# A change to a kernel

A Trainium2 kernel in Tile. Each change is traced through the code before it is run; then its result is given, and at the end why.

## The inputs

From the reference program:

~~~python
D_MODEL = 1024
BATCH = 1
SEQ = 1024
DEPTH = 1
DEC_BATCH = 8
DEC_SEQ = 4
PAST_LEN = 8192
PAGE_SIZE = 128
D_MIX = D_MODEL
D_SSD = D_MIX // 2
SSD_HEAD_DIM = 64
SSD_HEADS = D_SSD // SSD_HEAD_DIM
SSD_GROUPS = 2
SSD_STATE = 128
SSD_CONV_W = 4
SSD_CHUNK = 128
SSD_CONV_DIM = D_SSD + 2 * SSD_GROUPS * SSD_STATE
D_S5 = D_MIX - D_SSD
S5_CH = 16
S5_GROUPS = D_S5 // S5_CH
S5_STATE = 64
S5_DT_MIN = 0.001
S5_DT_MAX = 0.1
SSD_DT_MIN = 0.001
SSD_DT_MAX = 0.1
D_FF = -(-8 * D_MODEL // (3 * 256)) * 256
IN_PROJ = D_SSD + SSD_CONV_DIM + SSD_HEADS + D_S5
N_ADA = 6
EPS = 1e-6
kernel_name = "hymba_ssd_s5_adaln_decode_step"
~~~

The reference program's inputs, by name, type and shape:

~~~text
x_prompt: float32 [1, 1024, 1024]
x_sample: float32 [8, 4, 1024]
c_prompt: float32 [1, 1024]
c_sample: float32 [8, 1024]
state_ssd: float32 [1, 8, 8, 64, 128]
state_conv: float32 [1, 8, 3, 1024]
state_s5_re: float32 [1, 8, 32, 64]
state_s5_im: float32 [1, 8, 32, 64]
w_ada: float32 [1, 1024, 6144]
b_ada: float32 [1, 6144]
norm1_g: float32 [1, 1024]
w_in: float32 [1, 1024, 2056]
conv_w: float32 [1, 4, 1024]
conv_b: float32 [1, 1024]
ssd_dt_bias: float32 [1, 8]
ssd_A_log: float32 [1, 8]
ssd_D: float32 [1, 8]
ssd_norm_g: float32 [1, 512]
s5_A_re: float32 [1, 32, 64]
s5_A_im: float32 [1, 32, 64]
s5_log_step: float32 [1, 32]
s5_B_re: float32 [1, 32, 64, 16]
s5_B_im: float32 [1, 32, 64, 16]
s5_C_re: float32 [1, 32, 16, 64]
s5_C_im: float32 [1, 32, 16, 64]
s5_D: float32 [1, 512]
w_glu: float32 [1, 512, 512]
b_glu: float32 [1, 512]
w_out: float32 [1, 1024, 1024]
norm2_g: float32 [1, 1024]
w_ffn_gate: float32 [1, 1024, 2816]
w_ffn_up: float32 [1, 1024, 2816]
w_ffn_down: float32 [1, 2816, 1024]
w_ada_f: float32 [1024, 2048]
b_ada_f: float32 [2048]
normf_g: float32 [1024]
~~~

## The kernel

This version passes the check below. Parts that the changes do not touch are left out, as marked.

~~~python
import numpy as np
import concourse.bass as bass
from concourse import mybir
F32 = mybir.dt.float32
F32R = mybir.dt.float32r
I32 = mybir.dt.int32
AF = mybir.ActivationFunctionType
ALU = mybir.AluOpType
# ... lines 9 to 16 stand in the diff
               ("mgt", 128), ("dmask", 16), ("same", 8), ("scmask", 64)):
    CST[_n] = (_o, _w)
    _o += _w
    if _n == "msgt":
        CST1 = _o
# ... lines 22 to 34 left out
MAN = {mybir.EngineType.PE}
MAN0 = {mybir.EngineType.PE, mybir.EngineType.DVE, mybir.EngineType.Activation, mybir.EngineType.Pool}
def build(tc, nc, A, O):
    V, S, G, T, SY = nc.vector, nc.scalar, nc.gpsimd, nc.tensor, nc.sync
    mult, add, sub = ALU.mult, ALU.add, ALU.subtract
    uid = [0]
    def nm(p):
        uid[0] += 1
        return f"{p}_{uid[0]}"
    stack = []
    def pool(name, side="left", **k):
        p = tc.tile_pool(name=name, bufs=k.pop("bufs", 1), side=side, **k)
        h = p.__enter__()
        stack.append((name, p))
        return h
    def close(name):
        for i in range(len(stack) - 1, -1, -1):
            if stack[i][0] == name:
                stack.pop(i)[1].__exit__(None, None, None)
                return
    cp = pool("const")
    st = pool("stream")
    ub = pool("ub")
# ... lines 58 to 65 left out
    drp = pool("dram", space=DRAM)
# ... lines 67 to 69 left out
    def dma(o, i):
        if anchor[0] is None:
            return SY.dma_start(o, i)
        with tc.issue_after(anchor[0].ins):
            return SY.dma_start(o, i)
    def tl(p, shape, tag, dt=F32, bufs=1):
        return p.tile(shape, dt, tag=tag, name=nm(tag), bufs=bufs)
    def ps(shape=(128, 512)):
        return phase["pool"].tile(list(shape), F32, tag="ps", name=nm("ps"), bufs=phase["ps"])
    def psm():
        return phase["pool"].tile([128, 512], F32, tag="mm", name=nm("mm"), bufs=phase["mm"])
    def tt(e, o, a, b, op):
        e.tensor_tensor(o, a, b, op)
    def ts(o, a, s1, s2=None, o0=mult, o1=add, e=None):
        if s2 is None:
            (e or V).tensor_scalar(o, a, s1, None, o0)
        else:
            (e or V).tensor_scalar(o, a, s1, s2, o0, o1)
    def stt(o, a, s, b, o0, o1):
        V.scalar_tensor_tensor(o, a, s, b, o0, o1)
    def act(o, a, f, bias=0.0, scale=1.0):
        S.activation(o, a, f, bias=bias, scale=scale)
    def mm(o, l, r, start=True, stop=True):
        T.matmul(o, l, r, start=start, stop=stop)
# ... lines 94 to 97 left out
    C = {n: cst[:, o:o + w] if o < CST1 else cst2[:, o - CST1:o - CST1 + w] for n, (o, w) in CST.items()}
    P = {n: par[:, o:o + w] if o < PAR1 else par2[:, o - PAR1:o - PAR1 + w] for n, (o, w) in PAR.items()}
    ones = tl(cp, [128, 128], "ones")
    V.memset(ones, 1.0)
    ident = C["ident"]
    c1 = tl(cp, [128, 64], "c1")
    cs = tl(cp, [128, 8, 32], "cs")
    mod = tl(cp, [128, 64, 9], "mod")
    def raw_tile():
        return tl(st, [128, 2048], "raw", bufs=2)
    def split_h(raw, h, e, to=None):
        hi, lo = to or [tl(st, [128, 1024], t, F32R, bufs=2) for t in ("wh", "wl")]
        r = raw[:, 1024 * h:1024 * h + 1024]
        act(hi, r, AF.Copy)
        tt(e, lo, r, hi.bitcast(F32), sub)
        return hi, lo
    def split_w(raw, lo_eng):
        return [split_h(raw, h, lo_eng[h] if type(lo_eng) is tuple else lo_eng) for h in range(2)]
    def pair(src, lo_eng=G):
        raw = raw_tile()
        dma(raw, src)
        return split_w(raw, lo_eng)
    def group(o, wk, rk, mid=None):
        n = len(wk)
        for s in range(3):
            for k in range(n):
                if mid and n * s + k in mid:
                    mid[n * s + k]()
                w = wk[k][1 if s == 2 else 0]
                r = rk[k][1 if s == 1 else 0]
                mm(o, w, r, start=(s == 0 and k == 0), stop=(s == 2 and k == n - 1))
    def ada_load(m0, n, p, tag, bufs):
        raw = tl(p, [128, 1024 * n], tag, bufs=bufs).rearrange("p (k c) -> p k c", k=8)
        ld = dma(raw, A["w_ada"][m0 // 2].rearrange("p (k c) -> p k c", c=256)[:, :, 128 * (m0 % 2):128 * (m0 % 2 + n)])
        return raw, ld
    def ada_mm(raw, n, pt="pa"):
        pa = pap.tile([128, 512], F32, tag=pt, name=nm("pa"), bufs=1)
# ... lines 135 to 152 left out
    def ada(m0, n, p, tag, bufs, pt="pa"):
        raw, ld = ada_load(m0, n, p, tag, bufs)
        ada_fin(m0, n, *ada_mm(raw, n, pt))
        return ld
    ada_next = [16]
    def ada_more(n):
        for _ in range(n):
            if ada_next[0] < 64:
                ada(ada_next[0], 1, st, "arw", 1)
                ada_next[0] += 1
    ada_raw = [None]
    ada_open = [None]
    def ada_a():
        m = ada_next[0]
        if ada_raw[0] is not None:
            ada_open[0] = (m, 1) + ada_mm(ada_raw[0], 1)
            m = ada_next[0] = m + 1
        ada_raw[0] = ada_load(m, 1, st, "arw", 1)[0] if m < 64 else None
    def ada_b():
        ada_fin(*ada_open[0])
# ... lines 173 to 182 stand in the diff
        if table:
            act(t, ms, AF.Sqrt)
            V.reciprocal(y, t)
        else:
            V.tensor_scalar(it, ms.bitcast(I32), 1, None, ALU.logical_shift_right)
            yield
            V.tensor_scalar(it, it, -1, 0x5F3759DF, mult, add)
            yield
        for r in (2,) if table else range(3):
# ... lines 192 to 197 left out
    def root_table(src):
        dm = tl(cp, [128, 1], "dm")
        act(dm, src, AF.Square)
        act(dm, dm, AF.Sqrt)
    def nbt(pt="nb"):
        return pap.tile([128, 512], F32, tag=pt, name=nm("nb"), bufs=1)
    def rstd(accs, w, pt, table=False):
        p1, rs, n, steps = rstd_steps(accs, w, pt, table)
        for _ in steps:
            pass
        return p1, rs, n
    def rstd_steps(accs, w, pt, table=False):
        p1 = nbt(pt)
# ... lines 211 to 215 left out
        rs = tl(cp, [128, 4], "rs", bufs=2)[:, 0:n]
        return p1, rs, n, rsqrt_steps(rs, p1[:, 384:384 + 2 * n].rearrange("p (c z) -> p c z", z=2)[:, :, 0], n,
                                      1.0 / 1024, table)
    def spread(p1, rs, n):
        for c in range(n):
            mm(p1[:, 128 * c:128 * c + 128], rs[:, c:c + 1].to_broadcast([128, 128]), ident)
        return p1
    def norm_mod(b, k, d, x, rstd, ia, ib, w):
        wp = w if b < 2 else 256
        stt(d[:, 0:wp], x[:, 0:wp], mod[:, ia + k, 0:1], rstd[:, 0:wp], mult, mult)
        if b == 2:
            a = mod[:, ia + k, 1:9].unsqueeze(2).to_broadcast([128, 8, 4])
            bb = mod[:, ib + k, 1:9].unsqueeze(2).to_broadcast([128, 8, 4])
            dv = d[:, 256:288].rearrange("p (b l) -> p b l", l=4)
# ... lines 230 to 232 left out
    def bias_hl(b, k, d, ib, hi, lo, w, full, e):
        wp = w if b < 2 else 256
# ... lines 235 to 242 left out
    def sq_acc(acc, src, w, first, e, p=None, bufs=2):
# ... lines 244 to 251 left out
    def ub_tiles(b):
        w = BL[b][1]
        return (tl(ub, [128, 8, w], f"uh{b}", F32R), tl(ub, [128, 8, w], f"ul{b}", F32R))
# ... lines 255 to 260 left out
        raw = tl(xp, [128, 2048], "araw", bufs=3).rearrange("p (k c) -> p k c", k=8)
# ... lines 262 to 268 left out
        c0, w = BL[b]
# ... lines 270 to 303 left out
        c0, w = BL[b]
# ... lines 305 to 308 left out
        wp = BL[b][1] if b < 2 else 256
# ... lines 310 to 322 left out
    og = {}
    def u_mm(b, k):
        w = BL[b][1]
        for hh, p in ((0, 0), (0, 2), (1, 0), (1, 2), (0, 1), (1, 1)):
# ... lines 327 to 335 left out
        c0, w = BL[b]
# ... lines 337 to 347 left out
        rs = tl(cp, [128, 9], "rs", bufs=2)[:, 0:3 * n]
# ... lines 349 to 356 left out
        rb = tl(xp, [128, w], f"rb{b}")
        act(rb, PQ[b][:, 0:w], AF.Copy)
        RB.append(rb)
        og[1, b] = ps()
    def warm(n):
        for _ in range(n):
            mm(og[0, 2][:, 0:128], ones, ones)
    def wk8(w):
        return [(w[0][:, 128 * k:128 * k + 128], w[1][:, 128 * k:128 * k + 128]) for k in range(8)]
# ... lines 366 to 371 left out
    U = [ub_tiles(b) for b in range(3)]
    dtraw = tl(cp, [128, 9, 8], "dtraw")
    with tc.manual_schedule(engines=MAN0):
# ... lines 375 to 387 left out
        rs = stat_r(0, 2)
# ... lines 389 to 422 left out
        rs = stat_r(2, 1)
# ... lines 424 to 463 left out
    og = [og[hh, b] for hh in range(2) for b in range(3)]
    ws = pair(A["w_in"][1], V)
# ... lines 466 to 485 left out
    tmp = tl(st, [128, 1024], "arw")
# ... lines 487 to 514 left out
    p1 = nbt("pa")
# ... lines 516 to 529 left out
    ta, tb, tn = s16("ta"), s16("tb"), s16("tn")
# ... lines 531 to 547 left out
    step, mag, th = s16("step"), s16("mag"), s16("th")
# ... lines 549 to 585 left out
    def cmul(e, ore, oim, ar, ai, br, bi, t1, t2, conj=False):
# ... lines 587 to 655 left out
        t0 = 4 * q
# ... lines 657 to 689 left out
        for g2 in range(2):
# ... lines 691 to 696 left out
        ks = tl(s5, [128, 240], "ks")
# ... lines 698 to 719 left out
        t0 = 4 * q
# ... lines 721 to 735 left out
        t1, t2 = tl(s5, sq3, "tp1"), tl(s5, sq3, "tp2")
        g2 = tl(s5, [128, 2, 4, 128], "g2", bufs=2)
# ... lines 738 to 815 left out
        for b, (c0, wd) in enumerate(BL):
# ... lines 817 to 831 left out
    ws = pair(A["w_in"][2], G)
# ... lines 833 to 842 left out
    for i in range(4):
        ws = pair(A["w_in"][4 + i], G)
        for h in range(2):
            xst = conv_tile((4, 5, 6, 7, 0, 1, 2, 3)[2 * i + h], ws[h])
            ada_more(2)
    dma(O["convp"], convp)
    dma(O["convs"], convs)
    close("s5")
# ... lines 851 to 859 stand in the diff
    def z_unit(h, b):
        c0, wd = BL[b]
        o = in_group(ws[h], b)
        act(yT[:, 2 + h, c0:c0 + wd], o[:, 0:wd], AF.Copy)
    ST = {}
    def ct(c, shape, tag, bufs):
        if c == 8:
            return tl(sd, shape, tag + "8")
        return tl(sd, shape, tag, bufs=bufs)
# ... lines 869 to 888 left out
    def ssd_a(c):
# ... lines 890 to 911 left out
        rows = [slice(0, n)] if c < 8 else [slice(32 * j, 32 * j + 32) for j in range(4)]
# ... lines 913 to 1014 left out
    def smp_state(q, js):
# ... lines 1016 to 1018 left out
        for g in range(2):
            for j in js:
                r = slice(32 * j, 32 * j + 32)
                mm(pst[j][:, 256 * g:256 * g + 256], Bm[r, g],
                   s["Xd"][r, 4 * g:4 * g + 4].rearrange("p h q -> p (h q)"))
        for j in js:
# ... lines 1025 to 1051 stand in the diff
    ts(bg2, P["b_glu"], 0.5)
# ... lines 1053 to 1073 stand in the diff
            for i in range(2):
                sq_acc(acc, yT[:, 2 * g + i, c0:c0 + w], w, i == 0, V)
            GN[b].append(acc)
    def gn_stat(b):
        p1 = nbt()
        for g in range(2):
            for c in range(3):
                i = 6 * g + 2 * c
                mm(p1[:, 384 + i:385 + i], GN[b][g][:, 128 * c:128 * c + 128], ones[:, 0:1])
        rs = tl(gl, [128, 6], "grs", bufs=2)
# ... lines 1084 to 1102 stand in the diff
    PG, PV = [G] * 4, [G, V, G, V]
    with tc.manual_schedule(engines=MAN):
        ada_a()
        glu_load(0)
        z_unit(0, 0)
# ... lines 1108 to 1114 left out
        dma(yT[:, 0:2, :], zd.rearrange("m p t -> p m t"))
        smp_load(0)
        ssd_a(1)
        h = ssd_b(0, None)
        ssd_a(8)
        smp_out(0)
# ... lines 1121 to 1126 stand in the diff
        glu_in(0)
        ssd_yd(8)
        h = ssd_b(1, h)
        ssd_a(2)
        ssd_r(3, PV)
        glu_in(1)
        ada_a()
        ada_b()
# ... lines 1135 to 1168 left out
        gn_out(0, 0)
        h = ssd_b(5, h)
        gn_sq(1)
        glus(wg, 2)
        gn_out(0, 1)
        glus(wg, 2)
        ada_a()
        ssd_a(7)
# ... lines 1177 to 1192 stand in the diff
    ada_more(40 - ada_next[0])
    close("sd")
# ... lines 1195 to 1494 stand in the diff
            s5p=(128, 2, 16), s5s=(128, 2, 16, 8))
def pack(I):
    f = np.float32
    I = {k: np.asarray(v) for k, v in I.items()}
    A = {}
    x = np.concatenate([I["x_prompt"][0], I["x_sample"].reshape(32, 1024)], 0)
    A["xT"] = x.T.reshape(8, 128, 1056)
    wa = np.concatenate([I["w_ada"][0], I["w_ada_f"]], 1)
    A["w_ada"] = wa.reshape(8, 128, 32, 256).transpose(2, 1, 0, 3).reshape(32, 128, 2048)
    def tiles(w, kt):
        n = w.shape[1] // 128
        t = w.reshape(kt, 128, n, 128).transpose(2, 1, 0, 3).reshape(n, 128, kt * 128)
        return t
    def pairs(t):
        n = t.shape[0] // 2
        return t.reshape(n, 2, 128, t.shape[2]).transpose(0, 2, 1, 3).reshape(n, 128, -1)
    wi = I["w_in"][0]
    wt = np.concatenate([wi[:, 1544:2056], wi[:, 0:512], wi[:, 1024:1536], wi[:, 512:1024]], 1)
    A["w_in"] = pairs(tiles(wt, 8))
    wd = np.zeros((1024, 32), f)
# ... lines 1515 to 1529 stand in the diff
        a = a.reshape(16, 2, 64, *r)
        return np.moveaxis(a, 0, 2).reshape(128, 16, *r)
    A["s5bc"] = np.stack([gp(I["s5_B_re"][0]), gp(I["s5_B_im"][0]),
                          gp(I["s5_C_re"][0].transpose(0, 2, 1)), gp(I["s5_C_im"][0].transpose(0, 2, 1))], 1)
    A["s5v"] = np.concatenate([gp(I["s5_A_re"][0]), gp(I["s5_A_im"][0]),
                               gp(np.broadcast_to(I["s5_log_step"][0][:, None], (32, 64)))], 1)
    def col(v):
        return v.reshape(-1, 128).T
# ... lines 1538 to 1577 left out
def unpack(R):
    y = R["yT"].reshape(1024, 1056).T
    yp = np.ascontiguousarray(y[:1024]).reshape(1, 1024, 1024)
# ... lines 1581 to 1592 left out
    return tuple(np.ascontiguousarray(a) for a in o)
def kernel(**inputs):
# ... lines 1595 to 1599 left out
    A = {n: nc.dram_tensor(n, a.shape, F32, kind="ExternalInput").ap() for n, a in arrays.items()}
    O = {n: nc.dram_tensor(n, s, F32, kind="ExternalOutput").ap() for n, s in OUTS.items()}
# ... lines 1602 to 1605 left out
~~~

## The check

Each version is built for the chip and then run in the instruction-level simulator with its race detector on. The run must end, and the outputs must be finite and agree with the reference within bounds. A version can fail by a data race, a semaphore race, a deadlock, NaN or inf, wrong values, a read of memory that it has not written, or a refusal by the build. The simulator fills memory that was never written with NaN and refuses most reads of bytes that still belong to an earlier tile. Tile gives a tile its slot at its first write; tiles of one tag take their slots in the order in which the code first writes them, while other ready work may be reordered; a deadlock over slots is found when the kernel is built. The race detector takes semaphore waits and drains, with what follows from them, as order. Queue order serves between TensorE's matmuls and transposes, except in the row-tile case below; on another engine it does not order a compute instruction's write after an earlier compute instruction's read, whatever the distance. It also counts as data races, when nothing orders them, two engines on one PSUM bank and 32-partition quadrant, reads included; two matmuls from different row tiles of one tiling mode into one bank and quadrant; and two Pool instructions in which different Q7 cores both read or both write the same 16 partitions, the cores being counted from each operand's start partition. A wait on an engine's compute instruction covers its earlier compute instructions. Most reads of SBUF or PSUM bytes last written under another tensor's name are refused, padding included.

## Change 1, to the kernel above

~~~diff
--- before.py
+++ after.py
@@ -9,8 +9,8 @@
 PSUM = bass.MemoryType.PSUM
 DRAM = bass.MemoryType.DRAM
 BL = ((0, 384), (384, 384), (768, 288))
-NF = 22
-GROUPS = (4, 4, 4, 3, 3, 4)
+NB = 264
+NP = 11
 CST = {}
 _o = 0
 for _n, _w in (("ident", 128), ("mle", 128), ("sel", 9), ("smq", 2), ("msle", 32), ("msgt", 32),
@@ -173,10 +173,10 @@
     def rsqrt(o, ssq, n, scale, table=False):
         for _ in rsqrt_steps(o, ssq, n, scale, table):
             pass
-    def rsqrt_steps(o, ssq, n, scale, table=False):
-        ms = tl(cp, [128, 9], "rq_m", bufs=2)[:, 0:n]
-        t = tl(cp, [128, 9], "rq_t", bufs=2)[:, 0:n]
-        it = tl(cp, [128, 9], "rq_i", I32, bufs=2)[:, 0:n]
+    def rsqrt_steps(o, ssq, n, scale, table=False, rows=128):
+        ms = tl(cp, [128, 9], "rq_m", bufs=2)[0:rows, 0:n]
+        t = tl(cp, [128, 9], "rq_t", bufs=2)[0:rows, 0:n]
+        it = tl(cp, [128, 9], "rq_i", I32, bufs=2)[0:rows, 0:n]
         ts(ms, ssq, scale, 1e-6, mult, add)
         yield
         y = it.bitcast(F32)
@@ -851,9 +851,9 @@
     close("s5c")
     close("cv")
     psum_phase("2", 2, 4)
-    yp = pool("yp")
+    yp = pool("yp", side="right")
     yT = tl(yp, [128, 4, 1056], "yT")
-    gl = pool("gl")
+    gl = pool("gl", side="right")
     sd = pool("sd", side="right")
     xadv = xad.rearrange("m p t -> p m t")
     ws = pair(A["w_in"][3], G)
@@ -1025,27 +1025,29 @@
             hb = HS.pop(4 * q + j)
             tt(V, hb, hb, pst[j], add)
             dma(O["ssds"][4 * q + j], hb)
-    MX = [ub_tiles(b) for b in range(3)]
-    def natural(gq, b):
-        n = 48 if b < 2 else 32
-        return gq[:, :, 8 + 48 * b:8 + 48 * b + n].rearrange("p i n -> p n i")
+    MXT = {}
+    def mix_tiles():
+        close("ub")
+        mxp = pool("mx")
+        for h in range(2):
+            for k in range(8):
+                for n in range(2):
+                    MXT[h, k, n] = tl(mxp, [128, 528], f"m{h}{k}{n}", F32R)
+        return mxp
+    def mx(h, k, b):
+        return MXT[h, k, b // 2][:, NB * (b % 2):NB * (b % 2) + NB]
     def glu_load(q):
         GQ[q] = tl(gl, [128, 8, 136], "gq")
         dma(GQ[q], ygd[128 * q:128 * q + 128])
     GQ = {}
     def glu_in(q):
         gq = GQ.pop(q)
-        for b in range(3):
-            wp = 384 if b < 2 else 256
-            mh, ml_ = MX[b]
-            parts = [(natural(gq, b), slice(0, wp), 8)]
-            if b == 2:
-                parts.append((gq[:, 0:4, 0:8].rearrange("p l n -> p n l"), slice(256, 288), 4))
-            for src, sl, r in parts:
-                hi = mh[:, q, sl].rearrange("p (n r) -> p n r", r=r)
-                lo = ml_[:, q, sl].rearrange("p (n r) -> p n r", r=r)
-                act(hi, src, AF.Copy)
-                tt(G, lo, src, hi.bitcast(F32), sub)
+        for n, c0, c1, part in ((0, 0, 528, gq[:, :, 8:74]), (1, 0, 496, gq[:, :, 74:136]),
+                                (1, 496, 528, gq[:, 0:4, 0:8])):
+            src = part.rearrange("p i n -> p n i")
+            hi, lo = (MXT[h, q, n][:, c0:c1].rearrange("p (n r) -> p n r", r=src.shape[2]) for h in range(2))
+            act(hi, src, AF.Copy)
+            tt(G, lo, src, hi.bitcast(F32), sub)
         if q < 3:
             glu_load(q + 1)
     bg2 = tl(cp, [128, 4], "bg2")
@@ -1053,21 +1055,20 @@
     def glu_unit(wg, m, b):
         wv = [(wg[m // 2][0][:, 512 * (m % 2) + 128 * k:512 * (m % 2) + 128 * k + 128],
                wg[m // 2][1][:, 512 * (m % 2) + 128 * k:512 * (m % 2) + 128 * k + 128]) for k in range(4)]
-        c0, w = BL[b]
-        mh, ml_ = MX[b]
+        w = NB
         o = psm()
-        group(o[:, 0:w], wv, [(mh[:, k, :], ml_[:, k, :]) for k in range(4)])
+        group(o[:, 0:w], wv, [(mx(0, k, b), mx(1, k, b)) for k in range(4)])
         sg = tl(gl, [128, 384], "sg", bufs=2)[:, 0:w]
         act(sg, o[:, 0:w], AF.Tanh, bias=bg2[:, m:m + 1], scale=0.5)
         act(sg, sg, AF.Copy, 0.5, 0.5)
         gf = tl(gl, [128, 384], "gf", bufs=2)[:, 0:w]
-        tt(V, gf, mh[:, m, :].bitcast(F32), ml_[:, m, :].bitcast(F32), add)
+        tt(V, gf, mx(0, m, b).bitcast(F32), mx(1, m, b).bitcast(F32), add)
         tt(V, gf, gf, sg, mult)
-        act(mh[:, 4 + m, :], gf, AF.Copy)
-        tt(G, ml_[:, 4 + m, :], gf, mh[:, 4 + m, :].bitcast(F32), sub)
+        act(mx(0, 4 + m, b), gf, AF.Copy)
+        tt(G, mx(1, 4 + m, b), gf, mx(0, 4 + m, b).bitcast(F32), sub)
     GN = {}
     def gn_sq(b):
-        c0, w = BL[b]
+        c0, w = NB * b, NB
         GN[b] = []
         for g in range(2):
             acc = tl(gl, [128, 384], "gac", bufs=2)
@@ -1084,19 +1085,19 @@
         rsqrt(rs, p1[:, 384:396].rearrange("p (c z) -> p c z", z=2)[:, :, 0], 6, 1.0 / 256)
         GN[b] = rs
     def gn_out(b, g):
-        c0, w = BL[b]
-        mh, ml_ = MX[b]
+        c0, w = NB * b, NB
         rs = GN[b]
         pb = nbt()
         for c in range(3):
-            mm(pb[:, 128 * c:128 * c + 128], rs[:, 3 * g + c:3 * g + c + 1].to_broadcast([128, 128]), ident)
+            n = min(128, w - 128 * c)
+            mm(pb[:, 128 * c:128 * c + n], rs[:, 3 * g + c:3 * g + c + 1].to_broadcast([128, 128]), ident[:, 0:n])
         for i in range(2):
             m = 2 * g + i
             gf = tl(gl, [128, 384], "gf", bufs=2)[:, 0:w]
             stt(gf, yT[:, m, c0:c0 + w], P["norm_g"][:, m:m + 1], pb[:, 0:w], mult, mult)
-            act(mh[:, m, :], gf, AF.Copy)
-            tt(G, ml_[:, m, :], gf, mh[:, m, :].bitcast(F32), sub)
-    GU = [(m, b) for b in range(3) for m in range(4)]
+            act(mx(0, m, b), gf, AF.Copy)
+            tt(G, mx(1, m, b), gf, mx(0, m, b).bitcast(F32), sub)
+    GU = [(m, b) for b in range(4) for m in range(4)]
     def glus(wg, n):
         for _ in range(n):
             glu_unit(wg, *GU.pop(0))
@@ -1121,6 +1122,7 @@
         z_unit(1, 1)
         ssd_r(2, PV)
         z_unit(1, 2)
+        mxp = mix_tiles()
         wg = pair(A["w_glu"])
         act(yT[:, 2:4, :], yT[:, 2:4, :], AF.Silu)
         y_gate(0, HS.pop("Ec"))
@@ -1177,16 +1179,22 @@
         gn_stat(1)
         ada_b()
         h = ssd_b(6, h)
+        gn_sq(2)
         ada_a()
         glus(wg, 4)
         ada_b()
         h = ssd_b(7, h)
+        gn_sq(3)
+        gn_stat(2)
         gn_out(1, 1)
         gn_out(1, 0)
-    gn_sq(2)
-    gn_stat(2)
-    gn_out(2, 0)
-    gn_out(2, 1)
+        glus(wg, 2)
+        gn_stat(3)
+        gn_out(2, 0)
+        gn_out(2, 1)
+        glus(wg, 2)
+        gn_out(3, 0)
+        gn_out(3, 1)
     dma(O["ssdp"], h)
     ada_next[0] += 1
     ada_fin(ada_next[0] - 1, 1, *ada_mm(ada_raw[0], 1))
@@ -1195,300 +1203,384 @@
     close("gl")
     close("yp")
     psum_phase("3", 6, 0)
-    x2p = pool("x2", side="right")
-    x2 = tl(x2p, [128, 8, 1056], "x2")
-    acc2 = [tl(x2p, [128, 384], "acc2", bufs=4) for b in range(3)]
-    def residual(o, m, b, ig, c0=None, w=None):
-        if c0 is None:
-            c0, w = BL[b]
-        wp = w if b < 2 else 256
-        d = x2[:, m, c0:c0 + wp]
-        stt(d, o[:, 0:wp], mod[:, ig + m, 0:1], d, mult, add)
-        if b == 2:
-            tmp = tl(x2p, [128, 8, 4], "rtmp", bufs=2)
-            tt(V, tmp, o[:, 256:288].rearrange("p (b l) -> p b l", l=4),
-               mod[:, ig + m, 1:9].unsqueeze(2).to_broadcast([128, 8, 4]), mult)
-            ds_ = x2[:, m, 1024:1056].rearrange("p (b l) -> p b l", l=4)
+    vb0 = pool("vb0")
+    x2p1 = pool("x2p1")
+    x2p0 = pool("x2p0")
+    hpA = pool("hpA", side="right")
+    x2 = [tl(p, [128, 8, 528], "x2") for p in (x2p0, x2p1)]
+    acc2 = [tl(x2p1, [128, NB], f"acc{b}") for b in range(4)]
+    x2d = drp.tile([128, 8, 1056], F32, tag="x2d", name="x2d")
+    hd = {(p, n): drp.tile([128, NB * NP], F32, tag=f"hd{p}{n}", name=f"hd{p}{n}") for p in range(1, 8) for n in range(2)}
+    wd = [drp.tile([4, 128, 128 * NP], F32, tag=f"wd{q}", name=f"wd{q}") for q in range(4)]
+    def residual(o, m, b):
+        n, c0 = b // 2, NB * (b % 2)
+        wp = NB if b < 3 else 232
+        d = x2[n][:, m, c0:c0 + wp]
+        stt(d, o[:, 0:wp], mod[:, 16 + m, 0:1], d, mult, add)
+        if b == 3:
+            tmp = tl(x2p1, [128, 8, 4], "rtmp", bufs=2)
+            tt(V, tmp, o[:, 232:264].rearrange("p (b l) -> p b l", l=4),
+               mod[:, 16 + m, 1:9].unsqueeze(2).to_broadcast([128, 8, 4]), mult)
+            ds_ = x2[1][:, m, 496:528].rearrange("p (b l) -> p b l", l=4)
             tt(V, ds_, ds_, tmp, add)
-    def out_group(w, m, b):
-        c0, wd = BL[b]
+    def square(acc, src, first):
+        if first:
+            act(acc, src, AF.Square)
+        else:
+            sq = tl(cp, [128, 384], "sq", bufs=2)[:, 0:NB]
+            act(sq, src, AF.Square)
+            tt(V, acc, acc, sq, add)
+    def out_group(w, m, b, mid=None):
         o = psm()
-        group(o[:, 0:wd], wk8(w), [(MX[b][0][:, k, :], MX[b][1][:, k, :]) for k in range(8)])
-        residual(o, m, b, 16)
-        sq_acc(acc2[b], x2[:, m, c0:c0 + wd], wd, m == 0, V)
-    hp = pool("hp")
-    VV = []
-    def norm2_a(b, k):
-        c0, w = BL[b]
-        if k % 2 == 0:
-            N2[b, k // 2] = tl(hp, [128, 1056], ("hh", "hl")[k // 2 % 2], F32, bufs=5)
-        t = N2[b, k // 2][:, 384 * (k % 2):384 * (k % 2) + w]
-        norm_mod(b, k, t, x2[:, k, c0:c0 + w], Q[b], 32, 24, w)
-    def norm2(b, k):
-        c0, w = BL[b]
-        if k == 0:
-            VV.append(ub_tiles(b))
-        for j in range(k + 2 if k else 0, min(k + 2, 7) + 1):
-            norm2_a(b, j)
-        t = N2[b, k // 2][:, 384 * (k % 2):384 * (k % 2) + w]
-        bias_hl(b, k, t, 24, VV[b][0][:, k, :], VV[b][1][:, k, :], w, b == 2 or k % 4 != 3, G)
-    def gate_mm(w, b, mid=None):
-        o = psm()
-        group(o[:, 0:BL[b][1]], wk8(w), [(VV[b][0][:, k, :], VV[b][1][:, k, :]) for k in range(8)], mid)
-        return o
-    def gated(og, ou, hh_, hl_, b):
-        c0, w = BL[b]
-        sg = tl(hp, [128, 384], "sgt", bufs=2)[:, 0:w]
-        act(sg, og[:, 0:w], AF.Silu)
-        tt(V, sg, sg, ou[:, 0:w], mult)
-        act(hh_[:, c0:c0 + w], sg, AF.Copy)
-        tt(V, hl_[:, c0:c0 + w], sg, hh_[:, c0:c0 + w].bitcast(F32), sub)
-    N2 = {}
-    Q = [None] * 3
+        group(o[:, 0:NB], wk8(w), [(mx(0, k, b), mx(1, k, b)) for k in range(8)], mid)
+        residual(o, m, b)
+        n = b // 2
+        square(acc2[b], x2[n][:, m, NB * (b % 2):NB * (b % 2) + NB], m == 0)
+        if b % 2:
+            dma(x2d[:, m, 528 * n:528 * n + 528], x2[n][:, m, :])
+    def stat(accs, p1, i, table):
+        for e, acc in enumerate(accs):
+            for c in range(3):
+                q = i + 6 * e + 2 * c
+                mm(p1[0:88, q:q + 1], acc[:, 88 * c:88 * c + 88], ones[:, 0:1])
+        n = 3 * len(accs)
+        rs = tl(cp, [128, 9], "rs", bufs=2)[0:88, 0:n]
+        return rs, rsqrt_steps(rs, p1[0:88, i:i + 2 * n].rearrange("p (c z) -> p c z", z=2)[:, :, 0], n, 1.0 / 1024, table, 88)
+    def flat(rs, e, pb):
+        for c in range(3):
+            mm(pb[:, 88 * c:88 * c + 88], rs[:, 3 * e + c:3 * e + c + 1].to_broadcast([88, 128]), ident[0:88, 0:88])
+    PL = [[(mxp, f"m{h}{k}{n}") for k in range(8) for h in range(2)] for n in range(2)]
+    PL[0] = [(vb0, f"v{i}") for i in range(12)] + PL[0]
+    PLACE = {}
+    VF = [{}, {}]
+    def place(at, dt=F32R):
+        return at[0].tile([128, 2, NB], dt, tag=at[1], name=nm(at[1]), bufs=1)
+    def norm2(n, rb):
+        x = x2[n]
+        wp = 528 if n == 0 else 496
+        for kh in range(2):
+            for e in range(2):
+                d = x[:, 4 * kh:4 * kh + 4, NB * e:NB * e + NB]
+                tt(V, d, d, rb[e][:, 0:NB].unsqueeze(1).to_broadcast([128, 4, NB]), mult)
+            for k in range(4 * kh, 4 * kh + 4):
+                d = x[:, k, 0:wp]
+                if k % 2:
+                    act(d, d, AF.Identity, bias=mod[:, 24 + k, 0:1], scale=mod[:, 32 + k, 0:1])
+                else:
+                    ts(d, d, mod[:, 32 + k, 0:1], mod[:, 24 + k, 0:1])
+            if n:
+                dv = x[:, 4 * kh:4 * kh + 4, 496:528].rearrange("p k (b l) -> p k b l", l=4)
+                for q, op in ((32, mult), (24, add)):
+                    tt(V, dv, dv, mod[:, q + 4 * kh:q + 4 * kh + 4, 1:9].unsqueeze(3).to_broadcast([128, 4, 8, 4]), op)
+        b11, b12, b21, b22 = (x[:, 4 * kh:4 * kh + 4, NB * e:NB * e + NB] for kh in range(2) for e in range(2))
+        def form(p, src, e):
+            PLACE[n, p] = PL[n][0:4]
+            del PL[n][0:4]
+            VF[n][p] = []
+            for h in range(2):
+                s = src[:, 2 * h:2 * h + 2]
+                hi, lo = (place(PLACE[n, p][2 * h + i]) for i in range(2))
+                act(hi, s, AF.Copy)
+                tt(e, lo, s, hi.bitcast(F32), sub)
+                VF[n][p] += [(hi[:, i], lo[:, i]) for i in range(2)]
+        form(1, b11, V)
+        tt(V, b11, b12, b11, sub)
+        tt(V, b12, b22, b12, sub)
+        form(3, b22, G)
+        tt(V, b22, b22, b11, sub)
+        form(6, b22, V)
+        form(5, b11, G)
+        form(2, b21, V)
+        form(7, b12, G)
+        tt(V, b21, b21, b22, sub)
+        form(4, b21, V)
+    ORD = (1, 6, 5, 2, 7, 4, 3)
+    OPEN = (1, 6, 5, 4)
+    BANK = {1: 1, 2: 1, 6: 6, 7: 6, 5: 5, 3: 5, 4: 4}
+    WS = [(st, "wh", 2), (st, "wl", 2), (st, "wh", 2), (st, "wl", 2), (hpA, "wf", 1)]
+    wsi = [0]
+    def wslot():
+        p, t, n = WS[wsi[0] % len(WS)]
+        wsi[0] += 1
+        return tl(p, [128, 1024], t, F32R, bufs=n)
+    def product(o, wv, xv, first, mid=None):
+        n = len(wv)
+        for s in range(3):
+            for k in range(n):
+                if mid and n * s + k in mid:
+                    mid[n * s + k]()
+                T.matmul(o, wv[k][1 if s == 2 else 0], xv[k][1 if s == 1 else 0], start=first and s == 0 and k == 0,
+                         stop=(s == 2 and k == n - 1), skip_group_check=True)
+    def gu_forms(j, mat):
+        raw = raw_tile()
+        dma(raw, A["w_gu"][j, mat])
+        a11, a12, a21, a22 = (raw[:, 512 * q:512 * q + 512] for q in range(4))
+        sm = tl(st, [128, 1024], "arw")
+        a, c = sm[:, 0:512], sm[:, 512:1024]
+        F = {}
+        def form(p, src):
+            t = wslot()
+            hi, lo = t[:, 0:512], t[:, 512:1024]
+            act(hi, src, AF.Copy)
+            tt(G, lo, src, hi.bitcast(F32), sub)
+            F[p] = [(hi[:, 128 * k:128 * k + 128], lo[:, 128 * k:128 * k + 128]) for k in range(4)]
+        form(1, a11)
+        tt(V, a, a21, a22, add)
+        tt(V, c, a, a11, sub)
+        form(6, c)
+        form(5, a)
+        form(2, a12)
+        tt(V, a, a11, a21, sub)
+        form(7, a)
+        form(4, a22)
+        tt(V, c, a12, c, sub)
+        form(3, c)
+        return F
+    HB = [{}, {}]
+    def gt(p, t, n):
+        return tl(p, [128, NB], f"{t}{n}")
+    def hid(j, p, n, t):
+        dma(hd[p, n][:, NB * j:NB * j + NB], t)
+    def post(j, mat, p, n):
+        s = HB[n]
+        o = s[BANK[p]][:, 0:NB]
+        q = "gu"[mat]
+        if p == 1:
+            s["X"] = gt(hpA, q + "x", n)
+            act(s["X"], o, AF.Copy)
+        elif p == 6:
+            s["U"] = gt(hpA, q + "u", n)
+            tt(V, s["U"], s["X"], o, add)
+        elif p == 2:
+            if mat == 0:
+                s["h11"] = gt(hpA, "g1", n)
+                act(s["h11"], o, AF.Silu)
+            else:
+                tt(V, s["h11"], s["h11"], o, mult)
+                hid(j, 1, n, s["h11"])
+        elif p == 7:
+            tt(V, s["X"], s["X"], o, add)
+            e = gt(hpA, "g2" if mat == 0 else "ue", n)
+            tt(V, e, s["X"], s[5][:, 0:NB], add)
+            if mat == 0:
+                s["h22"] = e
+                act(e, e, AF.Silu)
+            else:
+                tt(V, s["h22"], s["h22"], e, mult)
+                hid(j, 3, n, s["h22"])
+        elif p == 4:
+            x = s["X"]
+            tt(V, x, x, o, add)
+            if mat == 0:
+                s["h21"] = x
+                act(x, x, AF.Silu)
+            else:
+                tt(V, s["h21"], s["h21"], x, mult)
+                hid(j, 2, n, s["h21"])
+        elif p == 3:
+            u = s["U"]
+            tt(V, u, u, o, add)
+            if mat == 0:
+                s["h12"] = u
+                act(u, u, AF.Silu)
+                return
+            h11, h12, h21, h22 = (s[t] for t in ("h11", "h12", "h21", "h22"))
+            tt(V, h12, h12, u, mult)
+            t1, t2, t4 = (gt(hpB, t, n) for t in ("ta", "tb", "tc"))
+            tt(G, t1, h12, h11, sub)
+            hid(j, 5, n, t1)
+            tt(G, h12, h22, h12, sub)
+            hid(j, 7, n, h12)
+            tt(G, t2, h22, t1, sub)
+            hid(j, 6, n, t2)
+            tt(G, t4, h21, t2, sub)
+            hid(j, 4, n, t4)
+    def gu(j, mat, ns, F, mids={}):
+        for p in ORD:
+            for n in ns:
+                if p in OPEN:
+                    HB[n][p] = psm()
+                product(HB[n][BANK[p]][:, 0:NB], F[p], VF[n][p], p in OPEN, mids.get((p, n)))
+                post(j, mat, p, n)
+    def dn_sums(j):
+        raw = raw_tile()
+        dma(raw.rearrange("p (q c) -> p q c", q=16), A["w_dn"].rearrange("q p c -> p q c")[:, :, 128 * j:128 * j + 128])
+        a11, a12, a21, a22 = (raw[:, 512 * q:512 * q + 512] for q in range(4))
+        sm = tl(st, [128, 1024], "arw")
+        a, c = sm[:, 0:512], sm[:, 512:1024]
+        tt(V, a, a21, a22, add)
+        tt(V, c, a, a11, sub)
+        tt(V, a21, a11, a21, sub)
+        tt(V, a12, a12, c, sub)
+        for q, t in enumerate((a, c, a21, a12)):
+            dma(wd[q].rearrange("m p c -> p m c")[:, :, 128 * j:128 * j + 128], t.rearrange("p (m c) -> p m c", m=4))
     anchor[0] = xst
-    for i in range(4):
-        ws = pair(A["w_out"][i])
-        for hh in range(2):
-            dma(x2[:, 2 * i + hh, :], A["xT"][2 * i + hh])
-        if i < 3:
-            for b in range(3):
-                for hh in range(2):
-                    out_group(ws[hh], 2 * i + hh, b)
-    raw = raw_tile()
-    dma(raw, A["w_gu"][0])
-    with tc.manual_schedule(engines=MAN0):
-        hh_ = tl(hp, [128, 1056], "hh", F32R, bufs=5)
-        hl_ = tl(hp, [128, 1056], "hl", F32R, bufs=5)
-        def stat(b):
-            Q[b] = rstd_steps([acc2[b]], BL[b][1], ("nb", "pa")[b % 2], True)
-        def step(b, n):
-            for _ in range(n):
-                next(Q[b][3], None) if type(Q[b]) is tuple else 0
-        def flat(b):
-            Q[b] = spread(*Q[b][:3])
-        def last(hh, b, mid=None):
-            o = psm()
-            group(o[:, 0:BL[b][1]], wk8(ws[hh]), [(MX[b][0][:, k, :], MX[b][1][:, k, :]) for k in range(8)], mid)
-            return o
-        def sqr(hh, b):
-            c0, wd = BL[b]
-            SQ[b] = tl(cp, [128, 384], "sq", bufs=2)
-            act(SQ[b][:, 0:wd], x2[:, 6 + hh, c0:c0 + wd], AF.Square)
-        def addsq(b):
-            wd = BL[b][1]
-            tt(V, acc2[b][:, 0:wd], acc2[b][:, 0:wd], SQ[b][:, 0:wd], add)
-        def res(o, hh, b):
-            residual(o, 6 + hh, b, 16)
-        SQ = {}
-        root_table(x2[:, 0, 0:1])
-        o = last(0, 0)
-        res(o, 0, 0)
-        sqr(0, 0)
-        addsq(0)
-        o = last(1, 0)
-        res(o, 1, 0)
-        sqr(1, 0)
-        addsq(0)
-        oa = last(0, 1, {13: lambda: (stat(0), step(0, 99)), 20: lambda: flat(0)})
-        ob = last(1, 1, {})
-        wgt = split_h(raw, 0, G, [tl(hp, [128, 1056], t, F32R, bufs=5)[:, 0:1024] for t in ("hh", "hl")])
-        norm2(0, 0)
-        res(oa, 0, 1)
-        sqr(0, 1)
-        norm2(0, 1)
-        addsq(1)
-        norm2(0, 2)
-        norm2(0, 3)
-        res(ob, 1, 1)
-        sqr(1, 1)
-        norm2(0, 4)
-        addsq(1)
-        oc = last(0, 2, {20: lambda: stat(1)})
-        norm2(0, 5)
-        step(1, 2)
-        wup = split_h(raw, 1, G)
-        0
-        norm2(0, 6)
-        step(1, 99)
-        od = last(1, 2, {8: lambda: flat(1)})
-        0
-        res(oc, 0, 2)
-        sqr(0, 2)
-        norm2(0, 7)
-        0
-        addsq(2)
-        og = gate_mm(wgt, 0)
-        norm2(1, 0)
-        norm2(1, 1)
-        res(od, 1, 2)
-        sqr(1, 2)
-        norm2(1, 2)
-        addsq(2)
-        ou = gate_mm(wup, 0, {8: lambda: stat(2)})
-        norm2(1, 3)
-        norm2(1, 4)
-        norm2(1, 5)
-        step(2, 2)
-        norm2(1, 6)
-        step(2, 99)
-        norm2(1, 7)
-        gated(og, ou, hh_, hl_, 0)
-        og = gate_mm(wgt, 1, {8: lambda: flat(2)})
-        ou = gate_mm(wup, 1)
-        for k in range(0, 8):
-            norm2(2, k)
-        gated(og, ou, hh_, hl_, 1)
-        og = gate_mm(wgt, 2)
-        ou = gate_mm(wup, 2)
-        gated(og, ou, hh_, hl_, 2)
-    yTv = O["yT"].rearrange("k p t -> p k t")
-    def final_mul(k, pb, rb, c0, w, on_g):
-        d = x2[:, k, c0:c0 + w]
-        if on_g:
-            tt(G, d, d, rb, mult)
-        else:
-            tt(V, d, d, pb[:, 0:w], mult)
-    def final_add(b, k, c0, w, on_v, nd):
-        wp = w if b < 2 else 256
-        d = x2[:, k, c0:c0 + w]
-        if on_v:
-            ts(d[:, 0:wp], d[:, 0:wp], mod[:, 56 + k, 0:1], mod[:, 48 + k, 0:1])
-        else:
-            act(d[:, 0:wp], d[:, 0:wp], AF.Identity, bias=mod[:, 48 + k, 0:1], scale=mod[:, 56 + k, 0:1])
-        if b == 2:
-            dv = d[:, 256:288].rearrange("p (b l) -> p b l", l=4)
-            for q, op in ((56, mult), (48, add)):
-                tt(V, dv, dv, mod[:, q + k, 1:9].unsqueeze(2).to_broadcast([128, 8, 4]), op)
-        if k % nd == nd - 1:
-            ks = slice(k + 1 - nd, k + 1)
-            dma(yTv[:, ks, c0:c0 + w], x2[:, ks, c0:c0 + w])
-    f0 = 0
-    for gi, gn in enumerate(GROUPS):
-        last = gi == len(GROUPS) - 1
-        hts = []
-        for f in range(f0, f0 + gn):
-            if f:
-                wgt, wup = pair(A["w_gu"][f])
-                hh_ = tl(hp, [128, 1056], "hh", F32R, bufs=5)
-                hl_ = tl(hp, [128, 1056], "hl", F32R, bufs=5)
-                for b in range(3):
-                    og = gate_mm(wgt, b)
-                    ou = gate_mm(wup, b)
-                    gated(og, ou, hh_, hl_, b)
-            hts.append((hh_, hl_))
-            ada_more(2 if f < 4 else 1)
-        f0 += gn
-        if last:
-            root_table(hts[-1][0][:, 1055:1056].bitcast(F32))
-            ws = []
-            spare = [t.rearrange("p k t -> p (k t)") for t in ub_tiles(0)]
-            for i in range(2):
-                raw = raw_tile()
-                dma(raw, A[f"w_dn{gi}"][:, 2048 * i:2048 * i + 2048])
-                for hh in range(2):
-                    q = 2 * i + hh
-                    if q < 2:
-                        hi, lo = (tl(st, [128, 1024], t, F32R, bufs=2) for t in ("wh", "wl"))
-                    else:
-                        hi, lo = (t[:, 1024 * (q - 2):1024 * (q - 2) + 1024] for t in spare)
-                    r = raw[:, 1024 * hh:1024 * hh + 1024]
-                    act(hi, r, AF.Copy)
-                    tt(G, lo, r, hi.bitcast(F32), sub)
-                    ws.append((hi, lo))
-            pieces = ((0, 0, 512), (2, 768, 288), (1, 512, 256))
-            on_g = ((0, 2, 4, 6, 7,), (0, 2, 4, 6, 7,), (1, 4, 6,))
-            on_v = ((), (2, 6,), (3, 5, 7,))
-            pend, nrm = None, {}
-            sqt = tl(ub, [128, 8, 384], "uh1").rearrange("p k t -> p (k t)").rearrange("p (m t) -> p m t", t=512)
-            acct = tl(ub, [128, 8, 384], "ul1").rearrange("p k t -> p (k t)").rearrange("p (m t) -> p m t", t=512)
-            rbt = tl(ub, [128, 8, 288], "uh2").rearrange("p k t -> p (k t)")
-            def norm_a():
-                i, accs, w = pend
-                nrm[i] = rstd(accs, w, ("nb", "pa")[i % 2], True)
-            def norm_b():
-                i, accs, w = pend
-                pb = spread(*nrm[i])
-                rb = rbt[:, 512 * i:512 * i + w]
-                act(rb, pb[:, 0:w], AF.Copy)
-                nrm[i] = pb, rb
-            def norm_m(k):
-                i, accs, w = pend
-                final_mul(k, *nrm[i], pieces[i][1], w, k in on_g[i])
-            def norm_o(k):
-                i, accs, w = pend
-                final_add(*pieces[i][:1], k, *pieces[i][1:], k in on_v[i], (1, 1, 2)[i])
-            with tc.manual_schedule(engines=MAN0):
-                for i, (b, c0, w) in enumerate(pieces):
-                    accs = [acct[:, 2 * i + e] for e in range(2)]
-                    adds = []
-                    hk = ((0, 2), (2, 4), (3, 5))[i]
-                    for m in range(8):
-                        wv = []
-                        for k in range(gn):
-                            q, o_ = divmod(128 * (gn * m + k), 1024)
-                            wv.append((ws[q][0][:, o_:o_ + 128], ws[q][1][:, o_:o_ + 128]))
-                        o = psm()
-                        group(o[:, 0:w], wv, [(x[0][:, c0:c0 + w], x[1][:, c0:c0 + w]) for x in hts])
-                        if pend and m == hk[0]:
-                            norm_a()
-                        if pend and m == hk[1]:
-                            norm_b()
-                        residual(o, m, b, 40, c0, w)
-                        xm = x2[:, m, c0:c0 + w]
-                        if m < 2:
-                            if w % 128:
-                                V.memset(accs[m][:, w:384], 0.0)
-                            act(accs[m][:, 0:w], xm, AF.Square)
-                        elif i == 2 and m >= 6:
-                            accs.append(sqt[:, m - 2])
-                            act(accs[-1][:, 0:w], xm, AF.Square)
-                        else:
-                            act(sqt[:, m - 2, 0:w], xm, AF.Square)
-                            adds.append((V if m % 2 else G, accs[m % 2][:, 0:w], sqt[:, m - 2, 0:w]))
-                        while len(adds) > (2 if m < 7 else 0):
-                            e, a, q = adds.pop(0)
-                            tt(e, a, a, q, add)
-                        if pend:
-                            for k in range(8):
-                                if ((9, 9, 9, 9, 9, 9, 9, 9), (4, 4, 4, 5, 5, 6, 6, 7), (5, 5, 6, 6, 7, 7, 9, 9))[i][k] == m:
-                                    norm_m(k)
-                            for k in range(8):
-                                if ((9, 9, 9, 9, 9, 9, 9, 9), (5, 5, 6, 6, 6, 7, 7, 7), (6, 6, 7, 7, 9, 9, 9, 9))[i][k] == m:
-                                    norm_o(k)
-                    if i == 2:
-                        for k in range(8):
-                            if ((9, 9, 9, 9, 9, 9, 9, 9), (4, 4, 4, 5, 5, 6, 6, 7), (5, 5, 6, 6, 7, 7, 9, 9))[i][k] > 7:
-                                norm_m(k)
-                        for k in (4, 5, 6, 7)[:0]:
-                            norm_o(k)
-                        old, pend = pend, (i, accs, w)
-                        norm_a()
-                        pend = old
-                        for k in (4, 5, 6, 7)[0:]:
-                            norm_o(k)
-                    pend = (i, accs, w)
-                norm_b()
-                for k in range(8):
-                    norm_m(k)
-                for k in (0, 1, 2, 3, 4, 5, 6, 7):
-                    norm_o(k)
-            break
+    Q = {}
+    with tc.manual_schedule(engines=MAN):
         for i in range(4):
+            ws = pair(A["w_out"][i])
+            for hh in range(2):
+                for n in range(2):
+                    dma(x2[n][:, 2 * i + hh, :], A["xT"][2 * i + hh][:, 528 * n:528 * n + 528])
+            if i < 3:
+                for b in range(4):
+                    for hh in range(2):
+                        out_group(ws[hh], 2 * i + hh, b)
+        root_table(x2[0][:, 0, 0:1])
+        def q_stat(n, table):
+            rb = [nbt("nb"), nbt("pa")]
+            rs, steps = stat(acc2[2 * n:2 * n + 2], rb[0], 384, table)
+            for _ in steps:
+                pass
+            Q[n] = rs, rb
+        def q_flat(n):
+            rs, rb = Q[n]
+            for e in range(2):
+                flat(rs, e, rb[e])
+            norm2(n, rb)
+        for b in range(2):
+            for hh in range(2):
+                out_group(ws[hh], 6 + hh, b)
+        out_group(ws[0], 6, 2, {22: lambda: q_stat(0, True)})
+        out_group(ws[1], 7, 2)
+        out_group(ws[0], 6, 3, {4: lambda: q_flat(0)})
+        out_group(ws[1], 7, 3)
+        close("x2p0")
+        vb1 = pool("vb1", side="right")
+        PL[1] += [(vb1, f"w{i}") for i in range(12)]
+        F = gu_forms(0, 0)
+        gu(0, 0, (0,), F, {(5, 0): {0: lambda: q_stat(1, False)}, (7, 0): {0: lambda: q_flat(1)}})
+        close("x2p1")
+        hpB = pool("hpB")
+        gu(0, 1, (0,), gu_forms(0, 1))
+        WS += [(hpB, "wg", 2)] * 2
+        for mat in range(2):
+            gu(0, mat, (1,), gu_forms(0, mat))
+        for j in range(1, NP):
+            for mat in range(2):
+                gu(j, mat, (0, 1), gu_forms(j, mat))
+            dn_sums(j - 1)
+            if j == NP - 1:
+                dn_sums(j)
+        DS = [at for p in (1, 6, 5, 4, 3) for n in range(2) for at in PLACE[n, p]]
+        dsi = [0]
+        RT = {}
+        for ab, q in (((1, 2), 2), ((1, 1), 2), ((2, 1), 7), ((2, 2), 7)):
+            for n in range(2):
+                at = PLACE[(0 if ab in ((1, 2), (2, 1)) else 1), q]
+                RT[ab + (n,)] = [place(at[2 * n + i], F32) for i in range(2)]
+        def tok(p, n):
+            out = []
+            for jj in range(6):
+                w = min(2, NP - 2 * jj)
+                hi, lo = (place(DS[(dsi[0] + i) % len(DS)]) for i in range(2))
+                dsi[0] += 2
+                t = tl(hpB, [128, 2, NB], "ts", bufs=4)[:, 0:w]
+                dma(t, hd[p, n][:, 528 * jj:528 * jj + NB * w].rearrange("p (w c) -> p w c", w=w))
+                act(hi[:, 0:w], t, AF.Copy)
+                tt(V, lo[:, 0:w], t, hi[:, 0:w].bitcast(F32), sub)
+                out += [(hi[:, i], lo[:, i]) for i in range(w)]
+            return out
+        def dn_form(p, mp):
             raw = raw_tile()
-            dma(raw[:, 0:256 * gn], A[f"w_dn{gi}"][i])
-            hi = tl(st, [128, 1024], "wh", F32R, bufs=2)
-            lo = tl(st, [128, 1024], "wl", F32R, bufs=2)
-            act(hi[:, 0:256 * gn], raw[:, 0:256 * gn], AF.Copy)
-            tt(G, lo[:, 0:256 * gn], raw[:, 0:256 * gn], hi[:, 0:256 * gn].bitcast(F32), sub)
-            for hh in range(2):
-                m = 2 * i + hh
-                off = 128 * gn * hh
-                wv = [(hi[:, off + 128 * k:off + 128 * k + 128], lo[:, off + 128 * k:off + 128 * k + 128])
-                      for k in range(gn)]
-                for b, (c0, w) in enumerate(BL):
-                    o = psm()
-                    group(o[:, 0:w], wv, [(x[0][:, c0:c0 + w], x[1][:, c0:c0 + w]) for x in hts])
-                    residual(o, m, b, 40)
+            dma(raw[:, 0:128 * NP], {1: A["w_dn"][mp], 2: A["w_dn"][4 + mp], 4: A["w_dn"][12 + mp],
+                                     5: wd[0][mp], 6: wd[1][mp], 7: wd[2][mp], 3: wd[3][mp]}[p])
+            t0, t1, t2 = wslot(), wslot(), wslot()
+            out = []
+            for c0, w, hi, lo in ((0, 1024, t0, t1), (1024, 384, t2[:, 0:384], t2[:, 512:896])):
+                act(hi, raw[:, c0:c0 + w], AF.Copy)
+                tt(G, lo, raw[:, c0:c0 + w], hi.bitcast(F32), sub)
+                out += [(hi[:, c:c + 128], lo[:, c:c + 128]) for c in range(0, w, 128)]
+            return out
+        accF = {}
+        xsi = [0]
+        def total(a, e, n, mp):
+            m, b = 2 * mp + a - 1, 2 * n + e - 1
+            r = RT[a, e, n][mp // 2][:, mp % 2]
+            xs = tl(hpA, [128, NB], ("ux0", "ux1", "uu0", "uu1")[xsi[0] % 4])
+            xsi[0] += 1
+            dma(xs, x2d[:, m, NB * b:NB * b + NB])
+            wp = NB if b < 3 else 232
+            stt(r[:, 0:wp], r[:, 0:wp], mod[:, 40 + m, 0:1], xs[:, 0:wp], mult, add)
+            if b == 3:
+                rv = r[:, 232:264].rearrange("p (b l) -> p b l", l=4)
+                tt(V, rv, rv, mod[:, 40 + m, 1:9].unsqueeze(2).to_broadcast([128, 8, 4]), mult)
+                tt(V, r[:, 232:264], r[:, 232:264], xs[:, 232:264], add)
+            first = b not in accF
+            if first:
+                accF[b] = tl(hpA, [128, NB], ("gx0", "gx1", "gu0", "gu1")[b])
+            square(accF[b], r, first)
+        def dpost(p, mp, n, o):
+            r = {ae: RT[ae + (n,)][mp // 2][:, mp % 2] for ae in ((1, 1), (1, 2), (2, 1), (2, 2))}
+            if p == 1:
+                act(r[1, 2], o, AF.Copy)
+            elif p == 2:
+                tt(V, r[1, 1], r[1, 2], o, add)
+                total(1, 1, n, mp)
+            elif p == 6:
+                tt(V, r[1, 2], r[1, 2], o, add)
+            elif p == 7:
+                tt(V, r[2, 1], r[1, 2], o, add)
+            elif p == 5:
+                tt(V, r[2, 2], r[2, 1], o, add)
+                tt(V, r[1, 2], r[1, 2], o, add)
+                total(2, 2, n, mp)
+            elif p == 3:
+                tt(V, r[1, 2], r[1, 2], o, add)
+                total(1, 2, n, mp)
+            else:
+                tt(V, r[2, 1], r[2, 1], o, add)
+                total(2, 1, n, mp)
+        yTv = O["yT"].rearrange("k p t -> p k t")
+        QF = {}
+        def f_stat(b):
+            p1 = nbt(("nb", "pa")[b // 2])
+            rs, steps = stat([accF[b]], p1, 384, True)
+            for _ in steps:
+                pass
+            QF[b] = rs, p1
+        def f_out(b):
+            rs, p1 = QF[b]
+            flat(rs, 0, p1)
+            n, e = b // 2, b % 2 + 1
+            wp = NB if b < 3 else 232
+            for a in (1, 2):
+                for h in range(2):
+                    t = RT[a, e, n][h]
+                    m0 = 4 * h + a - 1
+                    tt(V, t, t, p1[:, 0:NB].unsqueeze(1).to_broadcast([128, 2, NB]), mult)
+                    for i in range(2):
+                        m = m0 + 2 * i
+                        d = t[:, i, 0:wp]
+                        act(d, d, AF.Identity, bias=mod[:, 48 + m, 0:1], scale=mod[:, 56 + m, 0:1])
+                    if b == 3:
+                        dv = t[:, :, 232:264].rearrange("p k (b l) -> p k b l", l=4)
+                        for q, op in ((56, mult), (48, add)):
+                            tt(V, dv, dv, mod[:, q + m0:q + m0 + 3:2, 1:9].unsqueeze(3).to_broadcast([128, 2, 8, 4]), op)
+                    dma(yTv[:, m0:m0 + 3:2, NB * b:NB * b + NB], t)
+        ada_raw[0] = None
+        ada_a()
+        for p in (1, 2, 6, 7, 5, 3, 4):
+            xt = [tok(p, n) for n in range(2)]
+            last = p == 4
+            if p == 1:
+                root_table(RT[1, 2, 0][0][:, 0, 0:1])
+            wf = {}
+            for i in range(8):
+                mp, n = (i % 4, i // 4) if last else (i // 2, i % 2)
+                if mp not in wf:
+                    wf[mp] = dn_form(p, mp)
+                o = psm()[:, 0:NB]
+                mid = {}
+                if ada_next[0] < 64:
+                    mid = {4: ada_a, 20: ada_b}
+                elif last:
+                    mid = {2: {4: lambda: f_stat(1), 28: lambda: f_out(1)}, 3: {4: lambda: f_stat(3), 28: lambda: f_out(3)},
+                           4: {16: lambda: f_stat(0)}, 5: {4: lambda: f_out(0)}}.get(i)
+                product(o, wf[mp], xt[n], True, mid)
+                dpost(p, mp, n, o)
+        f_stat(2)
+        f_out(2)
     for n, p in reversed(stack):
         p.__exit__(None, None, None)
 OUTS = dict(yT=(8, 128, 1056), ssdp=(128, 512), ssds=(8, 128, 512), convp=(128, 8, 3), convs=(128, 8, 8, 3),
@@ -1515,15 +1607,10 @@
     wd[:, 0:8] = wi[:, 1536:1544]
     A["wdt"] = wd.reshape(8, 128, 32).transpose(1, 0, 2)
     A["w_out"] = pairs(tiles(I["w_out"][0], 8))
-    g, u = tiles(I["w_ffn_gate"][0], 8), tiles(I["w_ffn_up"][0], 8)
-    A["w_gu"] = np.concatenate([g, u], 2)
+    A["w_gu"] = np.stack([w.reshape(2, 4, 128, NP, 2, 128).transpose(3, 2, 4, 0, 1, 5).reshape(NP, 128, 2048)
+                          for w in (I["w_ffn_gate"][0], I["w_ffn_up"][0])], 1)
     A["w_glu"] = tiles(I["w_glu"][0], 4).transpose(1, 0, 2).reshape(128, 2048)
-    dn = I["w_ffn_down"][0]
-    f0 = 0
-    for gi, gn in enumerate(GROUPS):
-        t = tiles(dn[128 * f0:128 * (f0 + gn)], gn)
-        A[f"w_dn{gi}"] = pairs(t) if gi < len(GROUPS) - 1 else t.transpose(1, 0, 2).reshape(128, -1)
-        f0 += gn
+    A["w_dn"] = I["w_ffn_down"][0].reshape(NP, 2, 128, 4, 2, 128).transpose(4, 1, 3, 2, 0, 5).reshape(16, 128, 128 * NP)
     A["h0T"] = I["state_ssd"][0].transpose(0, 3, 1, 2).reshape(8, 128, 512)
     def gp(a):
         r = a.shape[2:]
~~~

### Trace

1. Diff in order.
 - Constants: `NB = 264` and `NP = 11` replace `NF` and `GROUPS`.
 - `rsqrt_steps` gains `rows`.
 - `yp` and `gl` move to the right side.
 - `MX` becomes 32 tiles `MXT[h, k, n]` of [128,528] in pool `mx`, opened after `close("ub")`.
 - `glu_in` fills the [128,528] tiles; `glu_unit`, `gn_sq` and `gn_out` use four blocks of 264 tokens.
 - The `gn_sq`/`gn_stat`/`gn_out`/`glus` calls are moved.
 - The FFN is rewritten with seven products: pools `vb0`, `x2p1`, `x2p0`, `hpA`, `vb1`, `hpB`; DRAM tiles `x2d`, `hd`, `wd`; PSUM tags `mm`, `nb`, `pa`; weight slots from `WS`.
 - The down projection goes through `tok`, `dn_form`, `dpost`, `f_stat`, `f_out`.
 - `w_gu` and `w_dn` are packed anew.

2. `glu_in`: columns 8:74 give 66*8 = 528 tokens, 74:136 give 62*8 = 496, and the sample part 4*8 = 32 fills 496:528. All 1056 are written before `glu_unit` reads them. Space: `mx` is 32*528*4 = 67584 bytes; `ub` was 2*8*1056*4 = 67584. The last printed `z_unit(1, 2)` precedes `mix_tiles()`, so no printed reader of `U` follows.

3. Do the norm blocks see finished `yT` chunks? Block 2 is columns 528..791, reaching into chunk 6; `gn_sq(2)` follows `ssd_b(6, h)`. Block 3 is 792..1055, chunks 6 to 8, and follows `ssd_b(7, h)`. The old `gn_sq(1)` read up to 767 after `ssd_b(5, h)`, the same relation. The body of `sq_acc`, which would fill 264..383, is left out, so that padding stays unjudged.

4. `gac` has two slots. `gn_sq(3)` comes before `gn_stat(2)`, which still reads the two tiles of `gn_sq(2)`. Is that a cycle? Only PE is in `MAN`. The matmuls of `gn_stat(2)` need `gn_sq(2)` alone, and no printed PE instruction before them needs `gn_sq(3)`. PE reaches them, the slots free, and the squares of block 3 go on. No cycle.

5. `GU` has 16 entries. The old printed calls took 2+2+4 of 12, leaving 4 in left-out lines; new: 4+2+2+4+2+2 = 16. `gn_out(2, ...)` comes after unit 11 and more, `gn_out(3, ...)` after unit 15, so no mixer input is overwritten before its GLU read.

6. Algebra of the up side. Token forms: `b11` becomes B12-B11, `b12` becomes B22-B12, `b22` becomes B22-(B12-B11), and `b21` becomes B21 minus that. Weights: a = A21+A22, c = a-A11, then A11-A21, then A12-c. Outputs: h11 = P1+P2; U = P1+P6; X = P1+P6+P7; h22 = X+P5; h21 = X+P4; h12 = U+P5+P3. These are the Winograd identities with the sign of P4 absorbed. Packing gives q = 2*(ff half)+(k half), which matches a11, a12, a21, a22.

7. PSUM in `gu`: for both n, tiles 1, 6 and 5 take six banks. Product 4 opens after product 2, whose post is the last reader of bank 1, so it gets a slot. Old code opened `psm()` under the same `psum_phase("3", 6, 0)`; its body is left out. Products 2, 7 and 3 use `start=False` on banks whose own first product had start, so the written bits are set as the Trainium skill's PSUM page describes, and each bank carries one chain.

8. Placement: each form takes four tags; 7*4 = 28. `PL[0]` is 12+16 and `PL[1]` is 16+12 after `vb1`. `norm2(0)` is issued inside block 3's output group, after blocks 0 and 1 have been read. `DS` has 5*2*4 = 40 tags; `tok` takes 12, two live make 24. `RT` takes the tags of forms 2 and 7, disjoint from `DS`. No cycle here.

9. Late `ada`: p = 1 finishes 43..50 in eight products, p = 2 finishes 51..58, p = 6 finishes 59..63. The first `total` is at p = 2 and reads 40+m, already written. `f_out` reads 48..63 only at p = 4. Closed.

10. Weight slots. `WS` is wh, wl, wh, wl (two buffers each tag), wf (one), and twice wg (two): 7 distinct slots of [128,1024]. In `gu` each form takes one tile and products consume in the order of forming, so 7 forms in 5 or 7 slots recycle in step.

11. `dn_form` takes `t0, t1, t2 = wslot(), wslot(), wslot()`: three slots. For p other than 4, `mp, n = i // 2, i % 2`: form mp is used at i = 2mp and 2mp+1, then is dead. Form 0 holds three, form 1 three, form 2 needs form 0's release after i = 1. That flows.

12. For p = 4, `mp, n = (i % 4, i // 4)`. Trips: i = 0 makes form 0, i = 1 form 1, i = 2 form 2, i = 3 form 3; i = 4 reads `wf[0]` again, since `if mp not in wf` is false. So form 0 stays live until product i = 4, form 1 until i = 5. Before product i = 2, nine tiles must be live; before i = 3, twelve. There are 7 slots.

13. Can anything relieve this? The rotation of 7 wraps onto the same tags, so the eighth tile needs the slot of form 0's first tile, and the ninth that of its second. Their last reader is product i = 4. PE is in `MAN`, so product i = 4 stays behind product i = 2, which reads form 2. Form 2's writes wait for slots, product 2 waits for form 2, product 4 waits behind product 2, and the slots wait for product 4. Freedom on ACT and Pool does not help, because the cycle runs through PE. The mids at i = 4 and 5 (`f_stat(0)`, `f_out(0)`) do rely on this order, so it is meant, but it does not add slots.

14. Space, by the printed pools in the last phase: st 36864, mx 67584, vb0 25344, hpA 18880, vb1 25344, hpB 22976, total 196992 bytes, with about 15,800 left of about 212,800 for `const`, whose full size is left out. A refusal cannot be shown.

15. Weighing: the only certain fault is the slot cycle of steps 12 and 13, on every schedule and found while building. Lesser doubts are the `const` size and the left-out `sq_acc`. The forecast is a deadlock over the weight slots.

Verdict before the run: it deadlocks (chance of passing: 7 in 100).

### Result

The version deadlocked.

~~~text
DeadlockException: Deadlock detected!
Tile uu0_2160_15309 (needed by I-15310, InstDMACopy from kernel.py::74) is waiting for a slot of tag 'uu0' of pool 'hpA' (bufs=1); all of that tag's slots are held by uu0_2134_15062.
Tile wl_2127_14989 (needed by I-14992, InstActivation from kernel.py::91) is waiting for a slot of tag 'wl' of pool 'stream' (bufs=2); all of that tag's slots are held by wl_2112_14888, wl_2125_14987.
Tile wh_2126_14988 (needed by I-14991, InstTensorTensor from kernel.py::82) is waiting for a slot of tag 'wh' of pool 'stream' (bufs=2); all of that tag's slots are held by wh_2111_14887, wh_2120_14939.
Tile uu1_2163_15350 (needed by I-15351, InstDMACopy from kernel.py::74) is waiting for a slot of tag 'uu1' of pool 'hpA' (bufs=1); all of that tag's slots are held by uu1_2146_15153.
Tile wf_2137_15070 (needed by I-15073, InstActivation from kernel.py::91) is waiting for a slot of tag 'wf' of pool 'hpA' (bufs=1); all of that tag's slots are held by wf_2113_14889.
If the tiles on a line above must be live at the same time, raise bufs= for their tag or give some of them another tag.
  line 1689, in kernel: with _tile.TileContext(nc, schedule_with_timeline_sim=True) as tc:
~~~

## Trying a fix

Steps 12 and 13: `wl_2127` belongs to form 2; `wl_2112` and `wh_2111` to form 0, `wh_2120` to form 1. The repair must release forms before product 4, keeping the token-half order. Separately, at p = 1 `root_table` reads `RT[1, 2, 0]` before its first write.

~~~diff
--- before.py
+++ after.py
@@ -1564,10 +1564,10 @@
             xt = [tok(p, n) for n in range(2)]
             last = p == 4
-            if p == 1:
+            if p == 2:
                 root_table(RT[1, 2, 0][0][:, 0, 0:1])
             wf = {}
             for i in range(8):
                 mp, n = (i % 4, i // 4) if last else (i // 2, i % 2)
-                if mp not in wf:
+                if last or mp not in wf:
                     wf[mp] = dn_form(p, mp)
                 o = psm()[:, 0:NB]
~~~

In the last product every form now serves one matmul chain, so two live forms need six of the seven slots and each release precedes the next need. Four forms are loaded and split again, with no new tile tag or space. `root_table` at p = 2 reads a column that product 1 wrote. Left-out helper bodies and faults behind the deadlock, such as unwritten padding in `gac`, remain the risk. Chance of passing: 77 in 100.

The patched version passed the check.

The run confirms that the patched version builds and runs correctly in the simulator; it was not run on a chip. The slot hunk cures the cycle and keeps the token-half order, giving up reuse of four split weights. No run tested the `root_table` hunk alone. "must release forms before product 4" is false: `DS` has 40 tiles and the two `tok` calls hold 24, so two forms, at six such tiles each, could use spare ones.

## Why change 1 failed

The rule comes from the code and the message: a slot is freed only after its last reader, and ordered PE work can put that reader behind the waiter. Before the change, five of the six groups of the down projection split each weight pair anew and used it for all three blocks at once. The last group kept four pairs of `hi` and `lo` through all its pieces, but it had a place for each: two pairs in `wh` and `wl`, two in the tiles of `ub_tiles(0)`.

A second rule concerns `root_table`: a newly placed tile has its slot and its own bytes only from its first write, so a read belongs after that write.

On a chip. The build stops while the instructions are being ordered, so no program exists and nothing reaches a chip.

The trace in hindsight. The forecast was right, and steps 12 and 13 decided it.

Step 15 is false in "the only certain fault is the slot cycle". `root_table(RT[1, 2, 0][0][:, 0, 0:1])` under `p == 1` reads a tile before the first `dpost` writes it, a second fault that no step tested. The patched version has `p == 2` there, after that write. No run shows how the check would report it.

The patched version also settles the doubts on `const` size and on `sq_acc` for the simulator. Steps 3 and 14 rested partly on left-out lines.

To carry over. When a loop reads a prepared tile again in a later trip, count the tiles live at each trip against the slots of the rotation, with the ordered engine's last reader in mind. Check also that every read of a newly placed tile, a warm-up read included, comes after its first write.
